# A change to a kernel

A Trainium2 kernel in raw Bass. Each change is traced through the code before it is run; then its result is given, and at the end why.

## The inputs

From the reference program:

~~~python
D_MODEL = 1024
BATCH = 1
SEQ = 256
DEPTH = 2
CTX_LEN = 256
GRID_W = 64
EPS = 1e-6
SSM_WIDTH = 512
SSM_GROUP = 16
SSM_GROUPS = SSM_WIDTH // SSM_GROUP
SSM_STATE = 64
DT_MIN = 0.001
DT_MAX = 0.1
RET_WIDTH = 512
RET_HEADS = 4
RET_HEAD_DIM = RET_WIDTH // RET_HEADS
RET_CHUNK = 128
ROPE_BASE = 10000.0
PEER_HEADS = 8
PEER_NKEYS = 128
PEER_EXPERTS = PEER_NKEYS * PEER_NKEYS
PEER_DKEY = 128
PEER_TOPK = 16
PEER_BLOCK = 128
IN_COLS = SSM_WIDTH + 4 * RET_WIDTH + 2 * D_MODEL
IN_SPLITS = (SSM_WIDTH, SSM_WIDTH + RET_WIDTH, SSM_WIDTH + 2 * RET_WIDTH,
             SSM_WIDTH + 3 * RET_WIDTH, SSM_WIDTH + 4 * RET_WIDTH,
             SSM_WIDTH + 4 * RET_WIDTH + D_MODEL)
kernel_name = "hybrid_s5_retention_peer_diffusion_trunk"
~~~

The reference program's inputs, by name, type and shape:

~~~text
x: float32 [1, 256, 1024]
c: float32 [1, 1024]
ctx: float32 [1, 256, 1024]
c_ctx: float32 [1024]
w_mod: float32 [2, 1024, 6144]
b_mod: float32 [2, 6144]
norm1_g: float32 [2, 1024]
norm2_g: float32 [2, 1024]
w_in: float32 [2, 1024, 4608]
ssm_B_re: float32 [2, 32, 64, 16]
ssm_B_im: float32 [2, 32, 64, 16]
ssm_C_re: float32 [2, 32, 16, 64]
ssm_C_im: float32 [2, 32, 16, 64]
ssm_D: float32 [2, 512]
ssm_lam_re_f: float32 [2, 32, 64]
ssm_lam_im_f: float32 [2, 32, 64]
ssm_log_dt_f: float32 [2, 32]
ssm_lam_re_b: float32 [2, 32, 64]
ssm_lam_im_b: float32 [2, 32, 64]
ssm_log_dt_b: float32 [2, 32]
w_ssm_glu: float32 [2, 512, 2048]
ret_decay_f: float32 [2, 4]
ret_decay_b: float32 [2, 4]
w_ret_up: float32 [2, 512, 1024]
w_out: float32 [2, 1024, 1024]
peer_w_q: float32 [2, 1024, 1024]
peer_sub_keys: float32 [2, 8, 2, 128, 64]
peer_u: float32 [2, 16384, 1024]
peer_v: float32 [2, 16384, 1024]
final_norm_g: float32 [1024]
~~~

## The kernel

This version passes the check below. Parts that the changes do not touch are left out, as marked.

~~~python
import math
from contextlib import ExitStack
import concourse.bass as bass
import numpy as np
from concourse import mybir
P = 128
DM = 1024
KD = DM // P
CTX, SEQ = 256, 256
TL = CTX + SEQ
DEPTH = 2
SSM = 512
# ... lines 13 to 15 left out
GRID_W = 64
EPS = 1e-6
NH, NK, TOPK = 8, 128, 16
# ... lines 19 to 25 left out
MOD_UNITS = 24
# ... lines 27 to 39 left out
C_SEL = 658
C_POW, C_DIAG = 660, 677
C_PAIR = 693
C_N = 757
# ... lines 44 to 47 left out
N_N = 376
# ... lines 49 to 64 left out
MOD_PARTS = {("route", 0, 1): (0, 2), ("route", 0, 0): (2, 5), ("route", 1, 1): (5, 6)}
MOD_W = MOD_UNITS // 6
def next_mod(stage):
    return list(MOD_PARTS).index(stage) if stage in MOD_PARTS else None
def mod_units(stage):
    s0, s1 = MOD_PARTS.get(stage, (0, 0))
    return MOD_W * (s1 - s0)
EARLY, LATE = 2 * MOD_UNITS // 6, 3 * MOD_UNITS // 6
# ... lines 73 to 96 left out
    for st in STAGES:
# ... lines 98 to 128 left out
        self.eng, self.sem, self.n, self.extra = eng, sem, 0, None
# ... lines 130 to 142 left out
def build_program(nc, a, until=None):
    stages = STAGES if until is None else STAGES[:until]
    ctx = ExitStack()
    with ctx:
        def sb(name, shape, dt=F32, on=ctx):
            return on.enter_context(nc.sbuf_tensor(name, shape, dt))
        def sem(name):
            return ctx.enter_context(nc.semaphore(name))
        lend = ExitStack()
        xT = sb("xT", [P, KD, TL], on=lend)
# ... lines 153 to 160 left out
        cst = sb("cst", [P, C_N])
        par = sb("par", [P, N_N])
        s5p = sb("s5p", [P, 6, LANES])
        lg = sb("lg", [P, DEPTH * 2 * RH])
        modT = sb("modT", [P, DEPTH, 6, KD, 2])
# ... lines 166 to 173 left out
        cond0 = sb("cond0", [P, KD, 32], on=lend)
        lend.close()
        dsk = sb("dsk", [P, 2 * DEPTH * S5_ITER, 16], on=mix)
        mcol = sb("mcol", [P, 48], on=mix)
        lend = ExitStack()
        hT = sb("hT", [P, KD, TL], on=lend)
# ... lines 180 to 208 left out
        mrow0 = sb("mrow0", [P, 2 * DM], on=sub)
# ... lines 210 to 215 left out
        rs1 = sb("rs1", [P, TL], on=sub)
# ... lines 217 to 269 left out
        first = ExitStack()
# ... lines 271 to 277 left out
        first = ExitStack()
        h2b = sb("h2b", [P, KD, 2, 192], F32R, on=first)
        idxB = sb("idxB", [P, 3, 192], on=first)
        actB = sb("actB", [P, 2, 192], on=first)
        wB = sb("wB", [P, 2, 384], F32R, on=first)
        whB, wlB = wB[:, :, 0:192], wB[:, :, 192:384]
        first.close()
        sb("first_space", [P, KD * 2 * DENSE + 3 * DENSE], on=peer)
        h2n = sb("h2n", [P, DM], on=peer)
# ... lines 287 to 294 left out
        h2x = sb("h2x", [P, DM], on=over)
# ... lines 296 to 304 left out
        gbuf = sb("gbuf", [P, 2, 2 * DM], on=over)
        yg = sb("yg", [P, DM], on=over)
        last_ = ExitStack()
        gateA = sb("gateA", [P, DENSE // 8, NEAR, 8], on=last_)
        gbufX = sb("gbufX", [P, 2 * DM], on=last_)
# ... lines 310 to 316 left out
        mrow1 = sb("mrow1", [P, 6 * DM], on=over)
# ... lines 318 to 339 left out
        yout = sb("yout", [P, 3, DM], on=over)
        sq3 = sb("sq3", [P, KD, 256], on=over)
        over.close()
        over = ExitStack()
        fout = sb("fout", [P, KD, 256], on=over)
# ... lines 345 to 351 stand in the diff
        mcst_in = sem("mcst_in")
        x_held = sem("x_held")
        x_low_back, x_half_back, x_back = sem("x_low_back"), sem("x_half_back"), sem("x_back")
# ... lines 355 to 357 left out
        cond_zero, cond_ready, mod_row, mod_col, mod_done = sem("cond_zero"), sem("cond_ready"), sem("mod_row"), sem("mod_col"), sem("mod_done")
# ... lines 359 to 369 left out
        h_scaled = sem("h_scaled")
# ... lines 371 to 404 left out
        ident = cst[:, C_ID:C_ID + P]
        hL = pj[:, 0:KD, 0:CTX]
        iota = cst[:, C_IOTA:C_IOTA + P]
        eps = cst[:, C_EPS:C_EPS + 1]
        def sp_(k):
            return s5p[:, k, :] if k < 6 else s5w[:, k - 6, :]
        def bc_part(l, i, n, s=slice(0, P)):
            if l:
                return xT[:, 4 * (i % 2) + n // 2, (n % 2) * P + s.start:(n % 2) * P + s.stop]
# ... lines 414 to 426 left out
        def unit_used(eng, u, i=None, per=0):
            n = u // RING + 1
            eng.wait_ge(used[u % RING], n if i is None else i * (per // RING) + n)
        def slot(u, k, n):
            return ring[:, u % RING, 0:k * n].rearrange("p (k n) -> p k n", n=n)
        CREDIT = {s.name: n for s, n in ((mod_row, 4), (gate_ready, 4), (gate_ps, 4), (w_ready, 2))}
        def count(eng, s, n):
            eng.wait_ge(s, n + CREDIT[s.name])
        def scaled(l, k, s):
            return (hs1 if l else xT)[:, k, s]
# ... lines 437 to 455 left out
            per = 8 * gathers(l) // (NK // RING)
            eng.wait_ge(gather_in[n % 2], i * per + 16 * ((gathers_before(l) + n) // 2 + 1))
# ... lines 458 to 466 stand in the diff
                    if n >= 1:
                        sp.wait_ge(used[u % RING], n)
                else:
                    sp.wait_ge(used[u % RING], i * (per // RING) + n)
                w = src.shape[-1]
                sp.dma_start(ring[:, u % RING, 0:w], src).then_inc(unit_in[u % RING], 16)
            def stream(u, src, count):
                head = RING if u < RING else 0
                for k in range(head):
                    load(u + k, src[k])
                turns_ = (count - head) // RING
                with sp.Fori(0, turns_) as i:
                    for k in range(RING):
                        load(u + head + k, src[bass.ds(i * RING + (head + k), 1)].rearrange("o p n -> (o p) n"), i, RING)
            def load_in(l, k, i=None):
                e, n = BASE[("experts", l, 0)] + k, units_before(("experts", l, 0)) + k - RING
                if i is not None:
                    sp.wait_ge(a_ready, i * RING + (n + 1))
                    src = a["experts"][l, bass.ds(i * RING + k, 1)].rearrange("o p n -> (o p) n")
                else:
                    if k >= RING:
                        sp.wait_ge(a_ready, n + 1)
                    else:
                        sp.wait_ge(used[e % RING], e // RING)
                    src = a["experts"][l, k]
                sp.dma_start(ring[:, e % RING, 0:DM], src[:, 0:DM]).then_inc(u_in[e % RING], 16)
            def load_out(l, k, i=None):
                e = BASE[("experts", l, 0)] + k
                sp.wait_ge(used[e % RING], e // RING if i is None else i + e // RING)
                src = a["experts"][l, k] if i is None else a["experts"][l, bass.ds(i * RING + k, 1)].rearrange("o p n -> (o p) n")
                sp.dma_start(ring[:, e % RING, DM:2 * DM], src[:, DM:2 * DM]).then_inc(unit_in[e % RING], 16)
# ... lines 498 to 502 left out
            def experts_turns(l, first, n):
                with sp.Fori(0, n) as i:
                    for k in range(RING):
                        load_in(l, first + k + 1, i)
                        load_out(l, first + k, i)
# ... lines 508 to 510 left out
                        load_in(l, k + 1)
                    load_out(l, k)
            for st in stages:
# ... lines 514 to 520 stand in the diff
                        if l == 0:
                            for m in (2 * k, 2 * k + 1):
                                load(u + late_at(m), a["w_mod"][0, EARLY + m])
                    sp.wait_ge(h_ready, KD * (norms_before(("norm1", l, 0)) + 1))
                    sp.dma_start(mcst[:, :], a["mixer_consts"]).then_inc(mcst_in, 16)
                    if l:
                        for i in range(2):
                            sp.dma_start(xT[:, 4 * i:4 * i + 4, 0:CTX], a["s5_bc"][l, i].rearrange("p (a b) -> p a b", b=CTX)
                                         ).then_inc(bc_in[i], 16)
                elif kind == "s5":
                    def taps(i):
                        n = 4 * l + i
                        sp.wait_ge(k_copied, n + 1)
                        scratch = a["k_scratch"][n]
                        sp.dma_start(scratch, kbar[:, :, :]).then_inc(k_out, 16)
                        sp.wait_ge(k_out, 16 * (n + 1))
                        for b in range(T8):
                            src = scratch.rearrange("(j r) g x -> r g j x", j=4)[0:16, :, :, 16 * b:16 * b + P]
                            dst = mk[16 * b:16 * b + 16, :, :].rearrange("p (g j) x -> p g j x", g=2)
                            sp.dma_start(dst, src).then_inc(m_in, 16)
                    if l:
                        for k in range(4):
                            load(u + k, a["w_side"][l, k])
                        for i in range(S5_ITER):
                            taps(i)
                            if i + 2 < S5_ITER:
                                sp.wait_ge(k_ps, i + 1)
                                sp.dma_start(xT[:, 4 * (i % 2):4 * (i % 2) + 4, 0:CTX],
                                             a["s5_bc"][l, i + 2].rearrange("p (a b) -> p a b", b=CTX)).then_inc(bc_in[i % 2], 16)
                            for k in range(3 * i + 4, min(3 * i + 7, 3 * S5_ITER)):
                                load(u + k, a["w_side"][l, k])
                    else:
                        load(u, a["s5_bc"][l, 0])
                        for k in range(3):
                            load(u + 1 + k, a["w_side"][l, k])
                        load(u + 4, a["s5_bc"][l, 1])
                        taps(0)
                    for i in range(1, S5_ITER if l == 0 else 1):
                        load(u + 4 * i + 1, a["w_side"][l, 3 * i])
                        load(u + 4 * i + 2, a["w_side"][l, 3 * i + 1])
                        if i + 1 < S5_ITER:
                            load(u + 4 * i + 4, a["s5_bc"][l, i + 1])
                        taps(i)
                        load(u + 4 * i + 3, a["w_side"][l, 3 * i + 2])
                elif kind == "ret":
                    load(u, a["dist"])
                elif kind == "merge":
                    stream(u, a["w_merge"][l], MERGE_UNITS)
                    stream(u + MERGE_UNITS, a["w_out"][l], OUT_UNITS)
                elif kind == "route":
                    if h == 1:
                        sp.wait_ge(x_ready, X_COUNT[("norm2", l, 1)] - OUT_UNITS + 1)
                        sp.dma_start(keys[:, :, :], a["keys"][l]).then_inc(keys_in, 16)
                    stream(u, a["w_q"][l], WQ_UNITS)
                    half = next_mod(st)
                    if last_mod(st):
                        stream(u + WQ_UNITS, a["w_mod"][0, EARLY + LATE:MOD_UNITS], LAST)
                    if half is not None:
                        s0, s1 = MOD_PARTS[st]
                        stream(u + WQ_UNITS + last_mod(st), a["w_mod"][1, MOD_W * s0:MOD_W * s1], MOD_W * (s1 - s0))
                elif kind == "gates" and l < DEPTH - 1:
                    gb = groups_before(st)
                    sp.wait_ge(gidx_ready, 1)
                    for s in range(SLOTS):
                        to, of = slice(MORE * s, MORE * (s + 1)), slice(NK // SLOTS * s, NK // SLOTS * (s + 1))
                        sp.dma_start(gidx2[to, :], placei[P - MORE:P, 0, of]).then_inc(more_in, 16)
                        sp.dma_start(gval2[to, :], pick[P - MORE:P, 0, 2, of]).then_inc(more_in, 16)
# ... lines 588 to 593 left out
                elif kind == "experts" and l < DEPTH - 1:
                    back = a["gate_scratch"].rearrange("m p n t -> p m n t")
                    load_in(l, RING)
                    for b in range(NEAR // BACK):
                        experts_turns(l, RING + BACK * b, BACK // RING)
                        s_ = slice(BACK * b, BACK * (b + 1))
                        for parity in range(2):
                            sp.wait_ge(spill_out[parity], 8 * spills_before(st))
                        count(sp, w_ready, units_before(st) + BACK * (b + 1))
                        sp.dma_start(gateA[:, :, s_, :], back[:, :, s_, :]).then_inc(gate_back, 16)
# ... lines 604 to 610 left out
                elif kind == "final":
                    sp.wait_ge(fin_ready, KD)
                    sp.dma_start(a["out"], fout[:, :, :]).then_inc(stored, 16)
                    sp.wait_ge(stored, 16)
        @block.gpsimd
        def _(pool):
            def gather(l, k):
                at = NK - gathers(l) + k
                pool.indirect_dma_start(gbuf[:, k % 2, :], None, a[f"expert_rows{l}"],
                                        bass.IndirectOffsetOnAxis(gidx[:, at:at + 1], 0)).then_inc(gather_in[k % 2], 16)
            for st in stages:
                kind, l, h = st
                if kind == "route":
# ... lines 624 to 629 left out
                    if p + 1 == routes_by(l):
                        pool.wait_ge(h_ready, KD * (norms_before(("norm2", l, h)) + 1))
                        kept = slice(CTX if l else 0, TL)
                        pool.dma_start(a["x_scratch"][:, :, kept], xT[:, :, kept]).then_inc(x_held, 16)
                elif kind == "gates":
                    gb, first = groups_before(st), NK - gathers(l)
                    idxT = peer_tiles(l)[1]
                    pool.wait_ge(gidx_ready, l + 1)
                    if l == DEPTH - 1:
                        for t_ in (gidx, gval):
                            pool.dma_start(t_[0:HALF, first:NK], t_[HALF:P, 0:NK - first]).then_inc(shift_in, 16)
# ... lines 641 to 645 left out
                    for n in range(dense_tokens(l) // 4):
                        k = 4 * n + 3
                        count(pool, gate_ps, gb + n - 3)
                        pool.tensor_scalar(hot[:, n % 4, 1, 3, :], iota, idxT[:, 1, k:k + 1], idxT[:, 2, k:k + 1],
                                           ALU.is_equal, ALU.mult).then_inc(hot_pool, 1)
                elif kind == "experts":
# ... lines 652 to 664 left out
                    lo_, up_ = slice(0, KD // 2), slice(KD // 2, KD)
                    mine, other = slice(CTX, TL), slice(0, CTX)
                    pool.wait_ge(a_ready, units_before(st) + NK)
                    pool.dma_start(xT[:, lo_, :], a["x_scratch"][:, lo_, :]).then_inc(x_low_back, 16)
                    pool.wait_ge(y_ready, l + 1)
                    pool.dma_start(xT[:, up_, mine], a["x_scratch"][:, up_, mine]).then_inc(x_half_back, 16)
                    pool.dma_start(xT[:, up_, other], a["x_scratch"][:, up_, other]).then_inc(x_back, 16)
# ... lines 672 to 675 left out
                                       ALU.add).then_inc(h_rebuilt, 1)
                elif kind == "ret" and l == 0:
                    pool.wait_ge(proj_out, 18)
# ... lines 679 to 685 stand in the diff
                n = norms_before(st)
                for k in range(KD):
                    pe.wait_ge(sq_ready, KD * n + k + 1)
                    last = mm(ps[:, mean_bank(st), 0:w], cst[:, C_ONES_D:C_ONES_D + P], sqb[:, k, :], k == 0, k == KD - 1)
                last.then_inc(mean_ready, 1)
            def mod_row_of(v, n, bank, cond, i=0):
                arrived(pe, v, i, RING)
                count(pe, mod_row, i * RING + (n - 3))
                w = slot(v, KD, 256)
                for half in range(2):
                    for j in range(4):
                        c = 2 * j + half
                        last = mm(ps[32 * j:32 * j + 32, bank, 0:256], cond[:, c, :], w[:, c, :], half == 0, half == 1)
                last.then_inc(used[v % RING], 1)
            def mod_rows(u, l, first, n, bank, cond):
                with pe.Fori(0, n // RING) as i:
                    for k in range(RING):
                        mod_row_of(u + k, l * MOD_UNITS + first + k, bank + k, cond, i)
            def mod_columns(l, s0, s1, row, bank, begin=0):
                count(pe, mod_row, l * MOD_UNITS + MOD_UNITS // 6 * s1)
                for c in range(s0 * KD, s1 * KD):
                    at = (c - begin * KD) * P
                    last = mm(ps[:, bank, 2 * c:2 * c + 2], row[:, at:at + P], cst[:, C_SEL:C_SEL + 2], True, True)
                last.then_inc(mod_col, 1)
            for st in stages:
# ... lines 711 to 720 stand in the diff
                    if st != ("norm2", 0, 0):
                        norm_mean(st, sq2, 256)
                elif kind == "final":
                    norm_mean(st, sq3, 256)
                elif kind == "front":
                    for k in range(FRONT_UNITS):
# ... lines 727 to 733 left out
                        if k < 4:
                            def token_rows(part, t, c):
                                s = slice(t * P, (t + 1) * P)
                                if k < 2:
                                    x = (hiP if part < 2 else loP)[:, c, s]
                                else:
                                    x = hHi[:, c, s] if part < 2 else low_part(l, c, s)
                                w = (low if part == 1 else high)[:, c * 256:c * 256 + 256]
                                o = ps[:, (0, 1, 6, 7)[t], 0:256] if k == 0 else ps[:, b + t // 2, (t % 2) * 256:(t % 2) * 256 + 256]
                                return mm(o, x, w, part + c == 0, part == 2 and c == KD - 1)
                            if k == 0:
                                for part in range(3):
                                    if part == 1:
                                        pe.wait_ge(fwl_ready, FRONT_UNITS * l + 1)
                                    for c in range(KD):
                                        if part == 0:
                                            pe.wait_ge(h_ready, KD * norms_before(("norm1", l, 0)) + c + 1)
                                        if part == 2:
                                            pe.wait_ge(lo_ready, KD * l + c + 1)
                                        for t in range(TL // P):
                                            last = token_rows(part, t, c)
                            else:
# ... lines 756 to 759 left out
                                for t in range(TL // P):
                                    for part in range(3):
                                        for c in range(KD):
                                            last = token_rows(part, t, c)
                        else:
                            pe.wait_ge(fwl_ready, FRONT_UNITS * l + k + 1)
                            for j in range(2):
                                for c in range(KD):
                                    s_ = slice((j * KD + c) * P, (j * KD + c + 1) * P)
                                    mm(ps[:, b + j, :], high[:, s_], hHi[:, c, :], c == 0, False)
                                    mm(ps[:, b + j, :], low[:, s_], hHi[:, c, :], False, False)
                                    last = mm(ps[:, b + j, :], high[:, s_], low_part(l, c, slice(0, TL)), False, c == KD - 1)
                        last.then_inc(used[f % RING], 1)
                        if l == 0:
                            if k == 1:
                                pe.wait_ge(proj_out, 1)
                            for m in (2 * k, 2 * k + 1):
                                mod_row_of(u + late_at(m), EARLY + m, 4 + m % 4, cond0)
                    if l == 0:
                        mod_columns(0, 2, 5, mrowL, 6, 2)
                elif kind == "s5":
# ... lines 781 to 783 left out
                    def chunks(i):
                        n = 4 * l + i
                        pe.wait_ge(ys_ready, max(n - 1, 0))
                        for g in range(8):
                            for h_ in range(2):
                                rows = unat[:, 8 * i + g, :, :].rearrange("p r c -> p (r c)")
# ... lines 790 to 1014 left out
                elif kind == "route":
# ... lines 1016 to 1057 left out
                    if half is not None:
                        pe.wait_ge(cond_ready, 2 + half)
# ... lines 1060 to 1062 left out
                        s0, s1 = MOD_PARTS[st]
# ... lines 1064 to 1072 left out
                    if not h or l == DEPTH - 1:
                        for c in range(KD):
                            part = h2d[:, c, :] if h else h2T[:, c, P:2 * P]
# ... lines 1076 to 1100 left out
                elif kind == "experts":
# ... lines 1102 to 1114 left out
                    def up(k, i):
                        v = u + k
                        pe.wait_ge(ulo_ready, i * RING + (ub + k + 1))
                        hi, lo_ = ehi[:, k % 2, :], elo[:, v % RING, 0:DM]
                        for c in range(KD):
                            s_ = slice(c * P, (c + 1) * P)
# ... lines 1121 to 1125 left out
                    def down(k, i, end=False):
                        v, last = u + k, None
                        pe.wait_ge(vlo_ready, i * RING + (ub + k + 1))
                        count(pe, w_ready, i * RING + (ub + k + 1))
                        hi, lo_ = ehi[:, 2 + k % 2, :], elo[:, v % RING, DM:2 * DM]
                        for tb in range(1 if l else tiles):
                            t_ = slice(tb * P, min((tb + 1) * P, D))
# ... lines 1133 to 1161 left out
                    if l:
                        pe.wait_ge(y_copied, 5)
                        pair = cst[:, C_PAIR:C_PAIR + 64]
                        for d in range(KD):
                            s_, o = slice(d * P, (d + 1) * P), ps[:, 4 + d // 2, (d % 2) * 256:(d % 2) * 256 + 256]
# ... lines 1167 to 1171 left out
                    else:
                        pe.wait_ge(y_copied, 3)
                        for d in range(KD):
                            s_ = slice(d * P, (d + 1) * P)
                            for q, part in enumerate((yout[:, 2, s_], yg[:, s_], yout[:, 0, s_], yout[:, 1, s_])):
                                last = pe.transpose(ps[:, d, q * P:(q + 1) * P], part, ident)
                            last.then_inc(y_col, 1)
# ... lines 1179 to 1189 stand in the diff
            def stddev(st, rs, w):
                n = norms_before(st)
                act.wait_ge(mean_ready, n + 1)
                act.activation(rs[:, 0:w], ps[:, mean_bank(st), 0:w], ACT.Sqrt, bias=eps).then_inc(std_ready, 1)
            def shifted(st, dst, w, lo, row):
                n = norms_before(st)
                for k in range(KD):
                    act.wait_ge(h_scaled, KD * n + k + 1)
                    for hf in range(w // 256):
                        side = hf if w > 256 else lo // CTX
                        s = slice(hf * 256, hf * 256 + 256)
                        d = dst[:, k, s]
# ... lines 1202 to 1205 left out
            def in_order(l):
                for k in range(KD):
                    for side in range(2):
                        s = slice(256 * side, 256 * side + 256)
# ... lines 1210 to 1221 left out
            def filled(cond, n):
                act.wait_ge(cond_zero, n)
                act.activation(cond[:, :, 0:2], par[:, N_C:N_C + 16].rearrange("p (k b) -> p k b", b=2), ACT.Copy
                               ).then_inc(cond_ready, 1)
            def mod_rows(u, row, first, n, bank):
                with act.Fori(0, n // RING) as i:
                    for k in range(RING):
                        unit_used(act, u + k, i, RING)
                        act.activation(row[:, bass.ds(i * (256 * RING) + 256 * (first + k), 256)],
                                       ps[:, bank + k, 0:256], ACT.Copy).then_inc(mod_row, 1)
            def merge_high(l, n):
                v = BASE[("merge", l, 0)] + n
                arrived(act, v)
                if n >= 2:
                    unit_used(act, v - 2)
                w = merge_width(n)
                act.activation(mwH[:, n % 2, 0:w], ring[:, v % RING, 0:w], ACT.Copy).then_inc(mwh_ready, 1)
            for st in stages:
                kind, l, h = st
                u = BASE[st]
# ... lines 1242 to 1248 stand in the diff
                    act.wait_ge(s5_angle, 1)
                    act.activation(sp_(S_R), sp_(S_LR), ACT.Exp)
# ... lines 1251 to 1258 stand in the diff
                        stddev(st, rs1, TL)
                    front_high(l, 0)
# ... lines 1261 to 1263 left out
                elif kind == "norm2" or kind == "final":
                    squares(st, sq2 if kind == "norm2" else sq3, CTX * h, 256)
# ... lines 1266 to 1268 left out
                elif kind == "front":
                    front_high(l, 1)
                    in_order(l)
                    for k in range(FRONT_UNITS):
                        unit_used(act, u + front_at(l, k))
# ... lines 1274 to 1289 left out
                        if l == 0:
                            for m in (2 * k, 2 * k + 1):
                                unit_used(act, u + late_at(m))
                                act.activation(mrowL[:, 256 * m:256 * m + 256], ps[:, 4 + m % 4, 0:256], ACT.Copy
                                               ).then_inc(mod_row, 1)
                        if k + 2 < FRONT_UNITS:
                            front_high(l, k + 2)
                        if k == 0:
                            act.wait_ge(pow_arg, l + 1)
                            own.link(act.activation(pw[:, 0, :, :], phase[:, :, :], ACT.Abs))
                            act.activation(pw[:, 0, :, :], pw[:, 0, :, :], ACT.Sin, scale=-TWO_PI_IN, bias=cst[:, C_HPI:C_HPI + 1])
                            act.activation(pw[:, 1, :, :], phase[:, :, :], ACT.Sin, scale=TWO_PI_IN)
# ... lines 1302 to 1308 stand in the diff
                    w_ = hi - lo
                    def tables(i):
                        n = 4 * l + i
# ... lines 1312 to 1315 left out
                        act.activation(cos, cos, ACT.Sin, scale=-TWO_PI_IN,
                                       bias=cst[:, C_HPI:C_HPI + 1])
# ... lines 1318 to 1324 left out
                    def taps_out(i):
# ... lines 1326 to 1328 left out
                        else:
                            unit_used(act, u + 4 * i)
# ... lines 1331 to 1351 left out
                    def side_out(k, i):
                        unit_used(act, side_at(l, k, i))
# ... lines 1354 to 1457 left out
                elif kind == "route":
                    p = passes_before(st)
                    def scores_out(k, p=p):
                        act.wait_ge(score_out, WQ_UNITS * p + k + 1)
                        b, first = 2 + 2 * (k % 2), 2 * (k == 0)
                        act.activation(sc[:, :, 4 * k + first:4 * k + 4, :].rearrange("p t a n -> p t (a n)"),
                                       ps[:, b:b + 2, P * first:4 * P], ACT.Copy).then_inc(score_ready, 1)
# ... lines 1465 to 1474 left out
                    def queries_out(k, u=u, p=p):
# ... lines 1476 to 1482 left out
                        first = k == 0
                        act.activation(qrT[:, 2 * k + first:2 * k + 2, :],
                                       ps[:, k % 2, 256 * first:512].rearrange("p (a b) -> p a b", b=256), ACT.Copy).then_inc(qr_ready, 1)
# ... lines 1486 to 1493 left out
                    if half is not None:
# ... lines 1495 to 1497 left out
                        s0, s1 = MOD_PARTS[st]
# ... lines 1499 to 1556 left out
                elif kind == "experts":
                    ub = units_before(st)
                    actT = peer_tiles(l)[3]
                    def u_high(k, i):
# ... lines 1561 to 1563 left out
                        act.activation(ehi[:, k % 2, :], ring[:, (u + k) % RING, 0:DM], ACT.Copy).then_inc(uhi_ready, 1)
# ... lines 1565 to 1567 left out
                    if not l:
                        for parity in range(2):
                            act.wait_ge(spill_out[parity], 8 * spills_before(st))
                        act.activation(h2x[:, :], gbufX[:, 0:DM], ACT.Copy).then_inc(more_moved, 1)
# ... lines 1572 to 1574 left out
                    def gathered(n, i):
                        act.wait_ge(dot_ready, i * turn + (gn + n + 1))
                        at, from_ = bass.ds(i * turn + n, 1), bass.ds(i * turn + (n + NK - gathers(l)), 1)
                        own.link(act.activation(ga[:, at], ga[:, at], ACT.Gelu))
                        act.activation(gw[:, at], ga[:, at], ACT.Copy, scale=gval[:, from_]).then_inc(gw_ready, 1)
                    def gathered_more(i):
                        act.wait_ge(more_dot, i + 1)
                        at = bass.ds(i, 1)
                        own.link(act.activation(ga2[:, at], ga2[:, at], ACT.Gelu))
                        act.activation(ga2[:, at], ga2[:, at], ACT.Copy, scale=gval2[:, at]).then_inc(more_gw, 1)
                    def step(k, i, ahead):
                        arrived(act, u + k, i, RING)
                        unit_used(act, u + k - 2, i, RING)
                        act.activation(ehi[:, 2 + k % 2, :], ring[:, (u + k) % RING, DM:2 * DM], ACT.Copy
# ... lines 1589 to 1596 left out
                        count(act, w_ready, i * RING + (ub + k - 1))
# ... lines 1598 to 1609 left out
                        act.activation(yout[:, tb, :], ps[:, 2 * tb:2 * tb + 2, :], ACT.Copy).then_inc(y_copied, 1)
        @block.vector
        def _(dve):
# ... lines 1613 to 1628 stand in the diff
                        d = dst[:, k, s_] if dst is not None else scaled(st[1], k, s_)
                        last = v.scalar_tensor_tensor(d, xT[:, k, lo + hf * 256:lo + hf * 256 + 256],
                                                      gains(k, side), rs[:, s_], ALU.mult, ALU.mult)
                    last.then_inc(done, 1)
            def mod_tables(l, s0, s1, src, n_done):
                dve.wait_ge(mod_col, n_done)
                b = par[:, N_BMOD + 48 * l + KD * s0:N_BMOD + 48 * l + KD * s1].unsqueeze(2).to_broadcast([P, KD * (s1 - s0), 2])
                last = v.tensor_tensor(modT[:, l, s0:s1, :, :].rearrange("p s k c -> p (s k) c"),
                                       src.rearrange("p (a c) -> p a c", c=2), b, ALU.add)
                for n in range(2):
                    if s0 <= 3 * n + 1 < s1:
                        link(last)
                        g = par[:, N_G + 16 * l + 8 * n:N_G + 16 * l + 8 * n + 8].unsqueeze(2).to_broadcast([P, 8, 2])
                        link(v.tensor_scalar(gain[:, l, n, :, :], modT[:, l, 3 * n + 1, :, :], 1.0, None, ALU.add))
                        last = v.tensor_tensor(gain[:, l, n, :, :], gain[:, l, n, :, :], g, ALU.mult)
                last.then_inc(mod_done, 1)
                dve.wait_ge(mod_done, n_done)
# ... lines 1646 to 1657 left out
            for st in stages:
                kind, l, h = st
                u = BASE[st]
                if kind == "mod":
                    v.memset(cond0[:, :, :], 0.0).then_inc(cond_zero, 1)
                    lr, li = par[:, N_LAM:N_LAM + 64], par[:, N_LAM + 64:N_LAM + 128]
# ... lines 1664 to 1668 left out
                    for part in (TP1, TP2, TP3):
                        link(v.scalar_tensor_tensor(sp_(S_TH), sp_(S_K), -part, sp_(S_TH), ALU.mult, ALU.add))
# ... lines 1671 to 1690 left out
                    link(v.tensor_tensor(sp_(S_T0), sp_(S_T0), sp_(S_T1), ALU.add))
                    link(v.tensor_tensor(sp_(S_BR), sp_(S_T0), sp_(S_T2), ALU.mult))
                    link(v.tensor_tensor(sp_(S_T0), sp_(S_SIN), lr, ALU.mult))
# ... lines 1694 to 1701 stand in the diff
                    for k in range(KD):
                        dve.wait_ge(h_ready, KD * norms_before(st) + k + 1)
                        for side in range(2):
                            s_ = slice(256 * side, 256 * side + 256)
# ... lines 1706 to 1711 left out
                    for k in range(KD):
                        for side in range(2):
                            s_ = slice(256 * side, 256 * side + 256)
# ... lines 1715 to 1717 left out
                elif kind == "norm2":
# ... lines 1719 to 1722 left out
                    t_, w = (slice(0, 192), 192) if l else (slice(0, 256), 256) if h else (slice(256, DENSE), P - MORE)
                    link(v.tensor_copy(h2[:, :, 0, t_], h2T[:, :, 0:w]))
                    v.tensor_tensor(h2[:, :, 1, t_], h2T[:, :, 0:w], h2[:, :, 0, t_].bitcast(F32), ALU.subtract)
                elif kind == "final":
                    normed(st, rs2, 256, fout, CTX, lambda k, s: par[:, N_FG + k:N_FG + k + 1], fin_ready)
                elif kind == "front":
                    lanes = slice(l * NG, (l + 1) * NG)
                    kk = cst[:, C_POW:C_POW + 17].unsqueeze(1).to_broadcast([P, NG, 17])
# ... lines 1731 to 1755 left out
                elif kind == "s5":
# ... lines 1757 to 1791 left out
                    def kernel_out(i):
# ... lines 1793 to 1798 left out
                        for at, k in ((0, 8), (8, 1)):
                            cr, ci = (bc_part(l, i, m).rearrange("p (g c) -> p g c", c=16).unsqueeze(2).to_broadcast([P, 8, k, 16])
                                      for m in (B_CRE, B_CIM))
                            pr, pi = (pw[:, c, 8 * i:8 * i + 8, 8 + at:8 + at + k].unsqueeze(3).to_broadcast([P, 8, k, 16])
                                      for c in range(2))
                            g0, g1 = (kernels[c][:, :, 16 * at:16 * at + 16 * k].rearrange("p g (k c) -> p g k c", c=16) for c in range(2))
# ... lines 1805 to 1812 left out
                            if at:
                                last.then_inc(g_ready, 1)
                            else:
# ... lines 1816 to 1822 stand in the diff
                        n = 4 * l + i
                        rst = scr[:, 2, :].rearrange("p (g c) -> p g c", c=NC)
                        v.memset(rst[:, :, 0:1], 0.0)
# ... lines 1826 to 1849 left out
                        f, b = slice(0, HALF), slice(HALF, P)
# ... lines 1851 to 1879 left out
                elif kind == "ret":
# ... lines 1881 to 1905 left out
                    for hd in range(RH):
                        b = 3 * ((hd + 1) % 2)
                        dve.wait_ge(score_ps, l * RH + hd + 1)
                        if hd == 0:
                            unit_used(dve, u)
                        if hd >= 2:
                            dve.wait_ge(o_ps, l * RH + hd - 1)
                        for g, (bank, which) in enumerate(((0, 1), (1, 0), (2, 0))[:3 if lo == 0 else 2]):
                            last = v.scalar_tensor_tensor(
                                sd[:, hd % 2, 2 * g:2 * g + 2, :].rearrange("p a t -> p (a t)"), ps[:, b + bank, :],
# ... lines 1916 to 1924 left out
                    def gated(half):
                        s_ = slice(2 * half, 2 * half + 2)
# ... lines 1927 to 1932 left out
                    def normal(half):
                        s_ = slice(2 * half, 2 * half + 2)
# ... lines 1935 to 1938 left out
                    def out_low(half):
                        s_ = slice(2 * half, 2 * half + 2)
# ... lines 1941 to 1947 left out
                    inverse(1)
                    out_low(0)
                    normal(1)
# ... lines 1951 to 1957 stand in the diff
                    def m_low(j):
                        dve.wait_ge(mh_ready, KD * l + j + 1)
                        v.tensor_tensor(mL[:, j, 0:w_], mT[:, j, 0:w_], mH[:, j, 0:w_].bitcast(F32), ALU.subtract).then_inc(ml_ready, 1)
                    dve.wait_ge(gates_on, 2 * l + 2)
                    for j in range(MERGE_UNITS):
                        dve.wait_ge(sg_ready, KD * l + j + 1)
                        unit_used(dve, u + j)
# ... lines 1965 to 1974 left out
                    for j in range(OUT_UNITS):
                        unit_used(dve, u + MERGE_UNITS + j)
                        if j + 2 < OUT_UNITS:
                            merge_low(l, MERGE_UNITS + j + 2)
                        for t in range(2):
                            for side in range(lo // CTX, 2):
                                k = 2 * j + t
                                xs = xT[:, k, CTX * side:CTX * side + 256]
# ... lines 1983 to 1986 left out
                elif kind == "route":
# ... lines 1988 to 1991 left out
                    for hd in range(NH + 1):
# ... lines 1993 to 2014 left out
                        if key:
                            one, two = top[:, :, 2 * hd, :], top[:, :, 2 * hd + 1, :]
                            for r0, r1, cols, at in CAND_ROWS:
                                n_, shape = (r1 - r0) * cols, [P, 2, r1 - r0, cols]
                                last = v.tensor_tensor(
                                    cand[:, :, at:at + n_].rearrange("p t (a b) -> p t a b", b=cols),
# ... lines 2021 to 2047 left out
                    dve.wait_ge(nth_ready, l + 1)
                    for k, c in ((TOPK // 2, slice(0, hw)), (TOPK, slice(hw, 2 * hw))):
                        last = v.tensor_tensor(eq[:, :, 0:k, c], rank[:, :, c].unsqueeze(2).to_broadcast([P, 2, k, hw]),
# ... lines 2051 to 2058 stand in the diff
                    v.tensor_tensor(late_, late_, tops.to_broadcast([P, 2 * TOPK, TOPK // 2, 2 * NH]), ALU.mult)
                    for s_ in range(2):
                        early = eq[:, s_, 0:TOPK // 2, 0:hw].rearrange("p k (j m) -> p k j m", j=TOPK // 2)
                        part = tops[:, TOPK * s_:TOPK * s_ + TOPK // 2]
                        last = v.tensor_tensor(early, early, part.to_broadcast([P, TOPK // 2, TOPK // 2, 2 * NH]), ALU.mult)
# ... lines 2064 to 2088 left out
                                                        ALU.mult, ALU.add))
                            v.tensor_copy(placei[:, 0, 0:P], place[:, P:2 * P])
                        v.tensor_copy(gidx[:, :], place[:, 0:P]).then_inc(gidx_ready, 1)
# ... lines 2092 to 2098 stand in the diff
                    dve.wait_ge(pick_col, routes_by(l))
                    dve.wait_ge(x_held, 16 * (l + 1))
                    dve.wait_ge(iota_ready, l + 1)
                    v.memset(zeros[:, :], 0.0).then_inc(zero_ready, 1)
                    row = ps[:, 0, 0:P]
                    for n in range(dense_tokens(l) // 4):
                        g, k = n % 4, 4 * n + 2
                        count(dve, gate_ps, gb + n - 3)
# ... lines 2107 to 2114 left out
                elif kind == "experts":
                    ub = units_before(st)
                    _, _, gate, actT, wh, wl = peer_tiles(l)
                    def u_low(k, i):
                        dve.wait_ge(uhi_ready, i * RING + (ub + k + 1))
                        r = (u + k) % RING
                        v.tensor_tensor(elo[:, r, 0:DM], ring[:, r, 0:DM], ehi[:, k % 2, :].bitcast(F32), ALU.subtract
# ... lines 2122 to 2126 left out
                    if not l:
# ... lines 2128 to 2130 left out
                        v.tensor_tensor(quad[:, :], cst[:, C_PAIR:C_PAIR + MORE], cst[:, C_PAIR + MORE:C_PAIR + 2 * MORE], ALU.add
                                        ).then_inc(quad_ready, 1)
                    def dot_more(j, i):
                        dve.wait_ge(more_rows, i * 16 + 16 * (j + 1))
                        rows = gbufX[:, 0:DM]
                        v.scalar_tensor_tensor(rows, rows, 1.0, h2x[:, :], ALU.mult, ALU.mult, accum_out=ga2[:, bass.ds(i + j, 1)]
                                               ).then_inc(more_dot, 1)
                    def add_more(j, i):
# ... lines 2139 to 2141 left out
                        v.scalar_tensor_tensor(yg2[:, :], gbufX[:, DM:2 * DM], ga2[:, bass.ds(i + j, 1)], yg2[:, :], ALU.mult, ALU.add
                                               ).then_inc(more_acc, 1)
                    def dot(n, i):
                        gather_arrived(dve, l, n, i)
                        at = bass.ds(i * per + n, 1)
                        rows = gbuf[:, n % 2, 0:DM]
                        v.scalar_tensor_tensor(rows, rows, 1.0, h2n[:, :], ALU.mult, ALU.mult, accum_out=ga[:, at]
                                               ).then_inc(dot_ready, 1)
                    def add_row(n, i):
# ... lines 2151 to 2153 left out
                        at = bass.ds(i * per + n, 1)
                        v.scalar_tensor_tensor(yg[:, :], gbuf[:, n % 2, DM:2 * DM], gw[:, at], yg[:, :], ALU.mult, ALU.add
                                               ).then_inc(acc_done, 1)
                    def step(k, i, ahead, first=0):
                        b, k = k % 2, first + k
# ... lines 2159 to 2221 left out
def constants():
# ... lines 2223 to 2248 left out
    for d in range(P):
        at = (t // GRID_W if d < 64 else t % GRID_W).astype(np.float32) * freqs[d % 32]
# ... lines 2251 to 2264 left out
    out["w_mod"] = tiles(f("w_mod"), 1, 256).reshape(L, MOD_UNITS, P, 2048)
# ... lines 2266 to 2326 left out
~~~

## The check

Each version is built for the chip and then run in the instruction-level simulator with its race detector on. The run must end, and the outputs must be finite and agree with the reference within bounds. A version can fail by a data race, a semaphore race, a deadlock, NaN or inf, wrong values, a read of memory that it has not written, or a refusal by the build. The simulator fills memory that was never written with NaN and refuses most reads of bytes that still belong to an earlier tile.

## Change 1, to the kernel above

~~~diff
--- before.py
+++ after.py
@@ -345,7 +345,8 @@
         over.close()
         peer.close()
         ps = ctx.enter_context(nc.psum_tensor("ps", [P, 8, 512], F32))
-        const_in = sem("const_in")
+        cst_in, par_in = sem("cst_in"), sem("par_in")
+        x_in = [sem(f"x_in{k}") for k in range(2)]
         unit_in = [sem(f"unit_in{s}") for s in range(RING)]
         u_in = [sem(f"u_in{s}") for s in range(RING)]
         keys_in = sem("keys_in")
@@ -458,9 +459,8 @@
         block = ctx.enter_context(nc.Block())
         @block.sync
         def _(sp):
-            sp.dma_start(cst[:, :], a["consts"]).then_inc(const_in, 16)
-            sp.dma_start(par[:, :], a["params"]).then_inc(const_in, 16)
-            sp.dma_start(xT[:, :, :], a["x_t"]).then_inc(const_in, 16)
+            sp.dma_start(par[:, :], a["params"]).then_inc(par_in, 16)
+            sp.dma_start(cst[:, :], a["consts"]).then_inc(cst_in, 16)
             def load(u, src, i=None, per=0):
                 n = u // RING
                 if i is None:
@@ -514,7 +514,13 @@
                 kind, l, h = st
                 u = BASE[st]
                 if kind == "mod":
-                    stream(u, a["w_mod"][0, 0:EARLY], EARLY)
+                    for k in range(MOD_W):
+                        load(u + k, a["w_mod"][0, MOD_W + k])
+                    for n in range(2):
+                        part = slice(n * KD // 2, (n + 1) * KD // 2)
+                        sp.dma_start(xT[:, part, :], a["x_t"][:, part, :]).then_inc(x_in[n], 16)
+                    for k in range(MOD_W):
+                        load(u + MOD_W + k, a["w_mod"][0, k])
                 elif kind == "front":
                     for k in range(FRONT_UNITS):
                         load(u + front_at(l, k), a["w_front"][l, k])
@@ -679,7 +685,7 @@
                     pool.dma_start(xT[:, :, :], a["x_t"]).then_inc(x_again, 16)
         @block.tensor
         def _(pe):
-            pe.wait_ge(const_in, 48)
+            pe.wait_ge(cst_in, 16)
             def mm(out, w, x, start, stop, **k):
                 return pe.matmul(out, w, x, start=start, stop=stop, **k)
             def norm_mean(st, sqb, w):
@@ -711,10 +717,19 @@
                 kind, l, h = st
                 u = BASE[st]
                 if kind == "mod":
+                    def part_columns(s, rows, bank):
+                        count(pe, mod_row, rows)
+                        for c in range(s * KD, (s + 1) * KD):
+                            last = mm(ps[:, bank, 2 * c:2 * c + 2], mrow0[:, c * P:c * P + P], cst[:, C_SEL:C_SEL + 2], True, True)
+                        last.then_inc(mod_col, 1)
+                    pe.wait_ge(cond_ready, 1)
+                    for k in range(MOD_W):
+                        mod_row_of(u + k, k, k, cond0)
+                    part_columns(1, MOD_W, 4)
                     norm_mean(("norm1", 0, 0), hT, TL)
-                    pe.wait_ge(cond_ready, 1)
-                    mod_rows(u, 0, 0, EARLY, 0, cond0)
-                    mod_columns(0, 0, 2, mrow0, 4)
+                    for k in range(MOD_W):
+                        mod_row_of(u + MOD_W + k, MOD_W + k, k, cond0)
+                    part_columns(0, 2 * MOD_W, 5)
                 elif kind == "norm1" and l:
                     norm_mean(st, sq1, TL)
                 elif kind == "norm2":
@@ -1179,11 +1194,14 @@
         @block.scalar
         def _(act):
             own = Chain(act, act_own)
-            act.wait_ge(const_in, 48)
+            act.wait_ge(cst_in, 16)
+            act.wait_ge(par_in, 16)
             def squares(st, sqb, lo, w):
                 for k in range(KD):
                     if st != STAGES[1]:
                         act.wait_ge(x_ready, x_for(st, k))
+                    elif k % (KD // 2) == 0:
+                        act.wait_ge(x_in[k // (KD // 2)], 16)
                     if k == KD // 2 and passes_done(st):
                         act.wait_ge(x_back, 16 * passes_done(st))
                     act.activation(sqb[:, k, :], xT[:, k, lo:lo + w], ACT.Square).then_inc(sq_ready, 1)
@@ -1242,7 +1260,6 @@
                 if kind == "mod":
                     own.link(act.activation(par[:, N_C:N_C + 16], par[:, N_C:N_C + 16], ACT.Silu))
                     filled(cond0, 1)
-                    squares(("norm1", 0, 0), hT, 0, TL)
                     own.link(act.activation(lg[:, :], par[:, N_DEC:N_DEC + 16], ACT.Exp))
                     own.link(act.activation(lg[:, :], lg[:, :], ACT.Copy, scale=-1.0))
                     act.activation(sp_(S_DT), par[:, N_LAM + 128:N_LAM + 192], ACT.Exp).then_inc(s5_lam, 1)
@@ -1251,8 +1268,15 @@
                     act.activation(sp_(S_SIN), sp_(S_T1), ACT.Sin)
                     act.activation(sp_(S_COS), sp_(S_T2), ACT.Sin, scale=-1.0,
                                    bias=cst[:, C_HPI:C_HPI + 1]).then_inc(s5_trig, 1)
+                    def rows_of(part, first):
+                        for k in range(MOD_W):
+                            unit_used(act, u + first + k)
+                            at = DM * part + 256 * k
+                            act.activation(mrow0[:, at:at + 256], ps[:, k, 0:256], ACT.Copy).then_inc(mod_row, 1)
+                    rows_of(1, 0)
+                    squares(("norm1", 0, 0), hT, 0, TL)
                     stddev(("norm1", 0, 0), rs1, TL)
-                    mod_rows(u, mrow0, 0, EARLY, 0)
+                    rows_of(0, MOD_W)
                 elif kind == "norm1":
                     if l:
                         squares(st, sq1, 0, TL)
@@ -1302,7 +1326,7 @@
                             act.activation(pmag, pmag, ACT.Exp)
                             act.activation(r8[:, :], s5p[:, S_LR, l * NG:(l + 1) * NG], ACT.Exp, scale=8.0).then_inc(pow_trig, 1)
                     if l == 0:
-                        act.wait_ge(mod_col, 2)
+                        act.wait_ge(mod_col, 3)
                         act.activation(mcol[:, :], ps[:, 6, 2 * 2 * KD:2 * 5 * KD], ACT.Copy).then_inc(mod_out, 1)
                 elif kind == "s5":
                     lo, hi = layer_width(l)
@@ -1613,16 +1637,18 @@
             own = Chain(dve, dve_own)
             link = own.link
             v = nc.vector
-            dve.wait_ge(const_in, 48)
+            dve.wait_ge(cst_in, 16)
+            dve.wait_ge(par_in, 16)
             for s_ in (mod_row, gate_ready, gate_ps, w_ready):
                 dve.sem_inc(s_, CREDIT[s_.name])
             def inverted(st, rs, w):
                 dve.wait_ge(std_ready, norms_before(st) + 1)
                 link(v.reciprocal(rs[:, 0:w], rs[:, 0:w]))
             def normed(st, rs, w, dst, lo, gains, done):
-                if st != ("norm1", 0, 0):
-                    inverted(st, rs, w)
+                inverted(st, rs, w)
                 for k in range(KD):
+                    if st == ("norm1", 0, 0) and k == 3:
+                        mod_tables(0, 0, 1, ps[:, 5, 0:2 * KD], 2)
                     for hf in range(w // 256):
                         side = hf if w > 256 else lo // CTX
                         s_ = slice(hf * 256, hf * 256 + 256)
@@ -1694,8 +1720,7 @@
                     link(v.tensor_tensor(sp_(S_T1), sp_(S_COS), li, ALU.mult))
                     link(v.tensor_tensor(sp_(S_T0), sp_(S_T0), sp_(S_T1), ALU.subtract))
                     link(v.tensor_tensor(sp_(S_BI), sp_(S_T0), sp_(S_T2), ALU.mult))
-                    inverted(("norm1", 0, 0), rs1, TL)
-                    mod_tables(0, 0, 2, ps[:, 4, 0:4 * KD], 1)
+                    mod_tables(0, 1, 2, ps[:, 4, 2 * KD:4 * KD], 1)
                 elif kind == "norm1":
                     normed(st, rs1, TL, None, 0, lambda k, s: gain[:, l, 0, k, s:s + 1], h_scaled)
                     front_low(l, 0)
@@ -1816,7 +1841,7 @@
                                 link(last)
                         dve.wait_ge(g_ready, n + 1)
                     def skips():
-                        dve.wait_ge(mod_col, 2)
+                        dve.wait_ge(mod_col, 3)
                         v.tensor_tensor(dsk[:, :, :], cst[:, C_DIAG:C_DIAG + 16].unsqueeze(1).to_broadcast([P, 16, 16]),
                                         par[:, N_D:N_D + 16].unsqueeze(2).to_broadcast([P, 16, 16]), ALU.mult).then_inc(d_ready, 1)
                     def states(i):
@@ -1951,7 +1976,7 @@
                     out_low(1)
                     if l == 0:
                         dve.wait_ge(mod_out, 1)
-                        mod_tables(0, 2, 5, mcol[:, :], 2)
+                        mod_tables(0, 2, 5, mcol[:, :], 3)
                 elif kind == "merge":
                     lo, hi = layer_width(l)
                     w_ = hi - lo
@@ -2051,8 +2076,8 @@
                                                nth[:, 0:k, c].unsqueeze(1).to_broadcast([P, 2, k, hw]), ALU.is_equal)
                     link(last)
                     if next_route(st):
-                        mod_tables(0, 5, 6, ps[:, 3, 10 * KD:12 * KD], 3)
-                        mod_tables(1, 0, 2, ps[:, 2, 0:4 * KD], 4)
+                        mod_tables(0, 5, 6, ps[:, 3, 10 * KD:12 * KD], 4)
+                        mod_tables(1, 0, 2, ps[:, 2, 0:4 * KD], 5)
                         normed(next_route(st), rs2, 256, h2T, 0, lambda k, s: gain[:, l, 1, k, s:s + 1], h_scaled)
                     tops = topf[:, :, :, :, :].rearrange("p s k t h -> p (s k) (t h)").unsqueeze(2)
                     late_ = eq[:, :, :, hw:2 * hw].rearrange("p s k (j m) -> p (s k) j m", j=TOPK // 2)
@@ -2092,7 +2117,7 @@
                     half = next_mod(st)
                     if half:
                         s0, s1 = MOD_PARTS[st]
-                        mod_tables(1, s0, s1, ps[:, 2, 2 * s0 * KD:2 * s1 * KD], 4 + half)
+                        mod_tables(1, s0, s1, ps[:, 2, 2 * s0 * KD:2 * s1 * KD], 5 + half)
                 elif kind == "gates":
                     gb = groups_before(st)
                     idxT = peer_tiles(l)[1]
~~~

### Trace

1. The diff, hunk by hunk.
- Semaphores: `const_in` becomes `cst_in`, `par_in`, `x_in[0..1]`.
- Sync head: `par`, then `cst`, each on its own semaphore; the `xT` load moves.
- Sync "mod": `w_mod` units 4..7, two `xT` halves, then units 0..3.
- PE head: waits `cst_in` 16.
- PE "mod": rows into banks 0..3, `part_columns` into bank 4, `norm_mean`, rows again, `part_columns` into bank 5; `mod_col` gains one increment.
- ACT head and `squares`: waits `cst_in`, `par_in`, and `x_in` at k = 0 and 4.
- ACT "mod": `squares` moves behind `rows_of(1, 0)`; `rows_of(0, MOD_W)` follows `stddev`.
- ACT "front": `mod_col` 2 becomes 3.
- DVE head: two waits; `normed` always inverts and calls `mod_tables` on bank 5 at k = 3.
- DVE "mod": `mod_tables(0, 1, 2, ...)` on bank 4, `inverted` removed.
- DVE `skips`, "ret", "route": all `mod_col`/`mod_done` counts rise by 1.

2. Constants. `MOD_W` = 24 // 6 = 4, `EARLY` = 8, `DM` = 1024. `RING` is not printed; the credit 4, `n - 3` and `4 + m % 4` fit RING = 4, with u = 0 for the first stage. The unit count of the stage stays 8.

3. Input semaphores. Each DMA now has its own semaphore, waited at 16, the full count that the Trainium skill (DMA: Bandwidth & Descriptors) names as the sign that all data landed. PE's printed lines read `cst`; ACT and DVE wait for both. Does anyone read `xT` unguarded? ACT `squares` waits `x_in[0]` at k = 0 (chunks 0..3) and `x_in[1]` at k = 4 (chunks 4..7). `STAGES` is left out; the old call already skipped `x_ready` through `STAGES[1]`, so it is the stage ("norm1", 0, 0). DVE reads and overwrites `xT` in `normed` only after `inverted` waits `std_ready` 1, which follows `mean_ready` 1, `sq_ready` 8 and both `x_in` waits. That chain covers the load and the write-after-read.

4. Sync loop. Units 0..3: n = 0, no wait, `unit_in[k]` reaches 16. Units 4..7: n = 1, `sp.wait_ge(used[k], 1)`, raised by PE's first rows. The `xT` halves are issued before these waits, so `squares` does not depend on them. Unit k holds `w_mod[4+k]`, unit 4+k holds `w_mod[k]`.

5. Rows, first part. PE waits `cond_ready` 1, then `mod_row_of(k, k, k, cond0)`: `count(pe, mod_row, k - 3)` is a wait for k + 1, at most 4, met by DVE's credit of 4. Bank k is written, `used[k]` becomes 1. ACT `rows_of(1, 0)` waits `used[k]` 1 and copies bank k to `mrow0[:, 1024 + 256k : ...]`, 1024..2048 in all, where the old loop put units 4..7 (`256 * (first + k)`). `mod_row` climbs 5..8. Data and position agree.

6. Columns of part 1. `count(pe, mod_row, 4)` waits for 8, all four copies. c runs 8..15: it reads `mrow0[:, 1024:2048]`, writes bank 4 columns 16..32, each matmul start and stop, so nothing accumulates. `mod_col` = 1. DVE reads `ps[:, 4, 16:32]`, 16 columns as [8, 2], against `modT[:, 0, 1:2]` as [8, 2]. With s0 = 1, s1 = 2, n = 0 gives 1 <= 1 < 2, so `gain[:, 0, 0]` is built; `mod_done` = 1 and DVE waits for it before `normed` uses the gain.

7. The moved `norm_mean`. Could it write a bank still being read? `mean_bank` is left out. In the old code the mean for this stage was written before rows in banks 0..3 and columns in bank 4. Now PE writes the mean bank after `mod_col` 1 while DVE may still read bank 4: PE waits only `sq_ready`, which DVE does not feed. And `part_columns(0, ..., 5)` waits `mod_row` 12, which ACT raises after `stddev` on its own queue. Bank 4 as the mean bank would collide with DVE's read; the move of part 0 to bank 5 and the printed lines do not show that it is 4. For banks 0..3 the second rows would overwrite the mean with only `mod_row` 5..8 awaited, but the old rows had the same exposure under weaker waits (credit only), which excludes banks 0..3. Banks 5 to 7 are ordered by the ACT queue as above.

8. Rows, second part. k = 0: v = 4, `arrived` for the second fill, `count` n - 3 = 1 waits 5, the copy out of bank 0. k = 3: v = 7, waits 8, the copy out of bank 3. `used[k]` becomes 2; ACT `unit_used(act, 4 + k)` waits 4 // 4 + 1 = 2 and writes `mrow0[:, 0:1024]`. `mod_row` ends at 12, eight increments as before. `part_columns(0, 8, 5)` waits 12, c = 0..7, bank 5 columns 0..16, `mod_col` = 2.

9. Deadlock test. ACT: `filled`, exps, `s5_angle` wait, trig, `rows_of(1)`, `squares`, `stddev`, `rows_of(0)`. PE: rows, columns, mean, rows, columns. ACT's `rows_of(1)` needs only PE's first rows, which need `cond_ready` and the credit. DVE: trig chain, `mod_col` 1, `std_ready` 1, k = 0..2, `mod_col` 2. `mod_col` 2 needs ACT's `rows_of(0)`, which precedes ACT's "norm1" stage and needs nothing from DVE. No cycle appears.

10. The shift table at k = 3. `modT[:, 0, 0]` is now written only inside `normed`, after `h_scaled` has reached 3. Who reads it? `shifted` waits `h_scaled` k + 1, so for k = 0..2 such a reader would be unordered with the write. For "norm1" the printed ACT lines show `front_high(l, 0)`, then, in "front", `front_high(l, 1)` and `in_order(l)`. The bodies of `in_order`, `shifted` and the end of "norm1" (1202–1221, 1261–1263) are left out, so the waits in front of the shift read are not printed and the diff changes none of them. No printed line shows the read ahead of the write; the question stays open as a risk. Inside the call, s0 = 0, s1 = 1 builds no gain; `mod_done` = 2.

11. Bank 4 and 5 reuse in "front". PE writes `4 + m % 4` after the k = 0 unit. Its last `token_rows` waited `h_ready` up to 8, downstream of `h_scaled` 8, which DVE raises after `dve.wait_ge(mod_done, 2)`. Both DVE reads are complete by then.

12. Counts. `mod_col`: 1, 2 in "mod", 3 from `mod_columns(0, 2, 5, ...)`. ACT and `skips` wait 3. "ret" `mod_tables` uses 3 after `mod_done` 2; routes use 4, 5, then 5 + half = 6, 7. Every old value is raised by one, matching the single added increment on each semaphore. DVE awaits `std_ready` once per norm, as before. `Square`, `Copy` and the DVE add with one PSUM input are legal.

13. Weighing. The new semaphores, ring order, `mod_row` credits, banks and counts all close on printed lines, and no certain fault was found. The riskiest closed access is the second write of banks 0..3, closed by `count(pe, mod_row, i * RING + (n - 3))`. Two points rest on unprinted lines: the read of the shift table `modT[:, 0, 0]` for chunks 0..2, and `mean_bank`. Either would show as a data race. The forecast is a pass, with that race as the main alternative.

Verdict before the run: it passes the check (chance of passing: 60 in 100).

### Result

The version failed with a data race.

~~~text
RaceCondition: Single-core race (core 0)
WRITE(modT) without proper synchronization with prior op READ(modT) which is Activation instruction #27, but this WRITE is only synchronized with Activation instructions through #25.
Prior Instruction I-8817 : ACT Activation wait:S[h_scaled]>=1 out=[dt.float32r@hiP_set+384:[[4096, 128], [1, 64], [-128, 4]]] in=[dt.float32@xT_set:[[4096, 128], [1, 256]], dt.float32@modT_set:[[192, 128], [1, 1]], 1, 0] func=ActivationFunctionType.Identity 
Current Instruction I-10860 : DVE TensorTensor wait:S[mod_col]>=2 out=[dt.float32@modT_set:[[192, 128], [1, 16]]] in=[dt.float32@ps_set+2560:[[4096, 128], [1, 16]], dt.float32@par_set:[[376, 128], [1, 8], [0, 2]]] op=AluOpType.add  update:S[mod_done]++1
~~~

## Trying a fix

Step 10 left this open: Activation #27 reads `modT` as bias after only `h_scaled` >= 1, while the k = 3 `mod_tables` writes those 16 columns after `mod_col` >= 2. ACT must wait for `mod_done` 2 before the chunks; moving the call ahead of k = 0 would delay DVE's scaling.

~~~diff
--- before.py
+++ after.py
@@ -1283,4 +1283,6 @@
                         stddev(st, rs1, TL)
                     front_high(l, 0)
+                    if l == 0:
+                        act.wait_ge(mod_done, 2)
                     shifted(st, hHi, TL, 0, 0)
                 elif st == ("norm2", 0, 0):
~~~

`mod_done` 2 is raised by the DVE add that writes the shift table, so every later ACT read follows it. `mod_col` 2 needs `rows_of(0, MOD_W)`, earlier in ACT's queue, so no cycle forms. DVE still scales three chunks first, and its own waits order later increments. Remaining risks are a shift read ahead of `front_high`, which is unlikely, and a second race in left-out lines or through `mean_bank`. A pass is likely. Chance of passing: 87 in 100.

The patched version passed the check.

The run confirms that the wait on `mod_done` 2 removes the race; the patched version was not run on a chip. It cures the fault with no order beyond the table that each chunk's shift needs: the patch's diff prints the call `shifted(st, hHi, TL, 0, 0)` directly after the new wait. DVE still scales chunks 0..2 before the shift table is written. "Those 16 columns" fits the write only: the read takes one per partition.

## Why change 1 failed

The rule that decides the case: a read and a write of the same bytes on two engines need proper synchronization, as the message puts it, here a semaphore chain. In the original kernel, `mod_tables(0, 0, 2, ...)` ended with `dve.wait_ge(mod_done, n_done)` before the first `h_scaled` increment, so that semaphore implied the table.

A chip would be harmed too (not run): the Trainium skill (Trainium Architecture — The Big Picture) says engines synchronize only through semaphores, so chunks 0..2 can take unwritten bytes as their shift.

The trace in hindsight. Step 10 reached the pair ("for k = 0..2 such a reader would be unordered with the write") and then dropped it: "the waits in front of the shift read are not printed". The per-chunk wait in `shifted`, `act.wait_ge(h_scaled, KD * n + k + 1)`, is printed; its activation is left out, and its call is first printed in the diff of the fix. The step assumed that an unseen wait might cover the read.

The diff excludes a cover through `mod_done`. It adds no ACT wait on it. An old wait for 1 is now met by the part 1 table alone, and an old wait for 2 in "norm1" could not have existed, since that count came only in "ret". The printed `h_scaled` wait does not reach 4 for chunks 0..2. Step 13 therefore ranked as an open risk a race that the printed lines already made likely.

Step 9 is also wrong that `rows_of(0)` "needs nothing from DVE": PE's rows need DVE's credit on `mod_row`, and `filled` waits for `cond_zero`, which DVE raises. DVE gives both before it waits for `mod_col`, so they form no cycle.

The second risk, `mean_bank` in step 7, stands unchanged in the patched version, and the check reported nothing there.

To carry over. When a table's write moves behind the first increments of a semaphore that used to imply it, list the table's readers on other engines and check that each is still ordered after the write, through the table's own completion count or another chain of semaphores that follows the write. If the diff adds no such wait, test whether any old wait value could still cover the read.
